# A change to a kernel

A Trainium2 kernel in raw Bass. Each change is traced through the code before it is run; then its result is given, and at the end why.

## The inputs

From the reference program:

~~~python
D_MODEL = 1024
BATCH = 1
SEQ = 512
DEPTH = 1
HEAD_DIM = 64
N_MIX_HEADS = D_MODEL // HEAD_DIM
HEADS_PER_MIXER = N_MIX_HEADS // 4
GROUP_WIDTH = HEADS_PER_MIXER * HEAD_DIM
Q_BLOCK = 128
MOBA_BLOCK = 256
MOBA_TOPK = 3
MLA_Q_RANK = D_MODEL // 4
MLA_KV_RANK = D_MODEL // 8
MLA_NOPE = HEAD_DIM
MLA_ROPE = HEAD_DIM // 2
MLA_V = HEAD_DIM
ROPE_THETA = 10000.0
DILATED_BRANCHES = ((128, 1), (512, 4), (2048, 16))
SWA_WINDOW = 128
SWA_KV_HEADS = 2
SWA_KV_WIDTH = SWA_KV_HEADS * HEAD_DIM
D_FF = 4 * D_MODEL
EPS = 1e-6
NEG = -1e30
COL_WIDTHS = (GROUP_WIDTH, GROUP_WIDTH, GROUP_WIDTH,
              MLA_Q_RANK, MLA_KV_RANK, MLA_ROPE,
              GROUP_WIDTH, GROUP_WIDTH, GROUP_WIDTH,
              GROUP_WIDTH, SWA_KV_WIDTH, SWA_KV_WIDTH)
IN_COLS = sum(COL_WIDTHS)
DEPTH_2 = 2
GRID_W = 64
CTX_LEN = 256
N_MIXERS = 4
NEG_INF = -1e30
F32 = jnp.float32
HY_ORDER = 2
HY_SHORT = 3
HY_EMB = 33
HY_FFN = 64
HY_FAST_DECAY = 0.3
HY_SLOW_DECAY = 1.5
SW_HQ = 16
def setup_inputs(seed=0):
    out = dict(first_inputs(seed))
    for name, value in second_inputs(seed + 1).items():
        if name != "x":
            out[name + "_2"] = value
    return out
def setup_inputs(seed=0):
    import zlib
    import numpy as np
    out = dict(_drawn_inputs(seed))
    spreads = {}
    factors = {'moba_q_g': 8.0,
     'moba_k_g': 8.0,
     'mla_qlat_g': 6.769,
     'mla_kvlat_g': 4.285,
     'mla_q_g': 6.448,
     'mla_k_g': 6.579,
     'dil_q_g': 8.0,
     'dil_k_g': 8.0,
     'swa_q_g': 8.0,
     'swa_k_g': 8.0,
     'swa_sinks': 200.0,
     'group_out_g': 3.55,
     'mlp_norm_g': 3.678,
     'ctx_2': 4.925,
     'ada_b_2': 3.053,
     'norm1_w_2': 8.0,
     'norm2_w_2': 40.684,
     'final_norm_w_2': 24.833,
     'hy_b_in_2': 7.391,
     'hy_short_b_2': 6.934,
     'hy_ffn_b1_2': 3.607,
     'hy_sin_freq_2': 8.0,
     'hy_b_out_2': 64.0,
     'sw_sink_2': 8.0,
     'c_ctx_2': 2.953}
    for name, (base, spread) in spreads.items():
        noise = np.random.default_rng([zlib.crc32(name.encode()), seed]).standard_normal(out[name].shape)
        drawn = base * np.exp(spread * noise) if base else spread * noise
        out[name] = jnp.asarray(drawn.astype(out[name].dtype))
    for name, factor in factors.items():
        out[name] = (out[name] * factor).astype(out[name].dtype)
    return out
~~~

## The kernel

This version passes the check below. Parts that the changes do not touch are left out, as marked.

~~~python
from contextlib import ExitStack
import numpy as np
import concourse.bass as bass
from concourse import mybir
ALU = mybir.AluOpType
ACT = mybir.ActivationFunctionType
F32 = mybir.dt.float32
F32R = mybir.dt.float32r
AX_X = mybir.AxisListType.X
P = 128
D = 1024
KD = D // P
SEQ = 512
CTX = 256
TOK = SEQ + CTX
LT, CT = SEQ // P, CTX // P
# ... lines 17 to 23 left out
N_EXP = 16
CAP_L, CAP_C = 2 * SEQ // N_EXP, 2 * CTX // N_EXP
NS = 3
CW = 512
# ... lines 28 to 54 left out
        self.handle = handle
        self.base = 0
    def at(self, n):
        return n + self.base
class Link:
    def __init__(self, eng, signal, start=0):
        self.eng, self.counter, self.start, self.n = eng, signal, start, 0
# ... lines 62 to 68 left out
        self.core, self.name = core, f"{name}{core.stages}"
        self.mem = ExitStack()
        self.used = []
    def sb(self, name, shape, dt=F32):
        return self.mem.enter_context(self.core.nc.sbuf_tensor(f"{self.name}_{name}", shape, dt))
    def ps(self, name, banks=1):
        return self.mem.enter_context(self.core.nc.psum_tensor(f"{self.name}_{name}", [P, banks * 512], F32))
    def counter(self, name, total):
        s = self.core.counter(name)
        self.used.append((s, total))
        return s
# ... lines 80 to 89 left out
        self.nc, self.ins, self.consts, self.ctx = nc, ins, consts, ctx
        self.counters = {}
        self.stages = 0
        sb = lambda n, s: ctx.enter_context(nc.sbuf_tensor(n, s, F32))
# ... lines 94 to 112 left out
    def counter(self, name):
        if name not in self.counters:
            self.counters[name] = Counter(self.ctx.enter_context(self.nc.semaphore(name)))
        return self.counters[name]
    def col(self, name, i=0, n=None):
        at, size = VEC_AT[name]
# ... lines 119 to 130 left out
        for dst, src in place(self.slot(n)):
# ... lines 132 to 154 left out
def setup_stage(core, mod):
    nc = core.nc
    with Stage(core, "setup") as st:
# ... lines 158 to 160 left out
        with st.run() as block:
            @block.sync
            def _(sp):
# ... lines 164 to 167 left out
                for i, loaded in enumerate(core.first_loaded):
                    part = slice(n * CW * i, n * CW * (i + 1))
# ... lines 170 to 188 left out
class Modulation:
    CHUNKS = 24
    def __init__(self, core, st):
        self.core = core
# ... lines 193 to 198 left out
    def part(self, st, n):
# ... lines 200 to 202 left out
        self.mod, self.core, self.n = mod, mod.core, n
# ... lines 204 to 210 left out
        core, r = self.core, self.first + i
# ... lines 212 to 239 left out
        core, end = self.core, self.first + self.n
# ... lines 241 to 244 left out
MOD_MLA, MOD_NORM_M, MOD_NORM_H, MOD_NORM_E, MOD_NORM_S, MOD_AXIAL, MOD_NORM_F = 5, 3, 4, 4, 2, 4, 2
class NormPart:
    def __init__(self, core, st, streams, fresh=False):
        self.core, self.streams, self.fresh = core, streams, fresh
# ... lines 249 to 265 left out
        core = self.core
# ... lines 267 to 291 left out
        nc, core = self.core.nc, self.core
# ... lines 293 to 312 left out
    def scale(self, dve, i, k):
# ... lines 314 to 316 left out
        return self.core.nc.vector.scalar_tensor_tensor(out=self.core.h[:, k, c0:c0 + n], in0=self.core.x[:, k, c0:c0 + n], scalar=self.gain[:, i, k:k + 1],
                                                        in1=self.spread_to[i][:, 0:n], op0=ALU.mult, op1=ALU.mult)
def norm_stage(core, name, streams, mod=None, mod_chunks=0, fresh=False, out=None):
    nc = core.nc
    h = core.h
    with Stage(core, name) as st:
        norm = NormPart(core, st, streams, fresh)
        scaled = st.counter("norm_scaled", KD * len(streams))
        part = mod.part(st, mod_chunks) if mod else None
# ... lines 326 to 366 left out
def product_stage(core, name, widths, tokens, tiles, move, by, take, then=None):
# ... lines 368 to 475 left out
def residual_stage(core, name, gate=None):
# ... lines 477 to 565 left out
def w_in_stage(core, cols, pairs):
# ... lines 567 to 573 left out
    with Stage(core, "w_in") as st:
# ... lines 575 to 625 left out
        with st.run() as block:
# ... lines 627 to 672 left out
            def _(act):
                def take(c, t):
                    act.wait_ge(w_used.handle, w_used.at(KD * (c + 1)))
                    act.wait_ge(rooted.handle, rooted.at(1))
                    nc.scalar.activation(cols[:, t, c * CW:c * CW + widths[c]], acc[(LT * c + t) % NB][:, 0:widths[c]], ACT.Copy,
                                         scale=col[:, 2, t:t + 1]).then_inc(kept["act"].handle, 1)
# ... lines 679 to 684 left out
                for c, width in enumerate(widths):
                    for k in range(KD):
# ... lines 687 to 712 left out
                        if f is not None and f % 2 == 0:
                            act.wait_ge(turned.handle, turned.at(f + 1))
                            act.wait_ge(gained.handle, gained.at(2))
                            nc.scalar.activation(pairs[:, f, :], small[:], ACT.Copy, scale=gain[:, PAIR_GAIN[f]:PAIR_GAIN[f] + 1]).then_inc(pair_kept["act"].handle, 1)
# ... lines 717 to 719 left out
            def _(dve):
# ... lines 721 to 727 left out
                for c, width in enumerate(widths):
                    for k in range(KD):
                        n = KD * c + k
                        if c == 0:
                            dve.wait_ge(h_high.handle, h_high.at(k + 1))
                            nc.vector.scalar_tensor_tensor(out=h_lo[:, k, :], in0=x[:, k, 0:SEQ], scalar=core.col("attn_norm_g", k, 1), in1=h_hi[:, k, :],
                                                           op0=ALU.mult, op1=ALU.subtract).then_inc(h_low.handle, 1)
                        dve.wait_ge(w_high.handle, w_high.at(n + 1))
                        nc.vector.tensor_tensor(w_lo[:, n % BUFS, 0:width], by_k(core.slot(n0 + c), width)[:, k, :], w_hi[:, n % BUFS, 0:width],
                                                ALU.subtract).then_inc(w_low.handle, 1)
# ... lines 738 to 776 left out
def mla_stage(core, cols, q, kf, v, turned_qk, mod, tables):
    nc, ins = core.nc, core.ins
    with Stage(core, "mla") as st:
# ... lines 780 to 788 left out
        pl = st.ps("pl")
        pq = [st.ps(f"pq{i}") for i in range(2)]
        pk = [st.ps(f"pk{i}") for i in range(2)]
        part = mod.part(st, MOD_MLA)
# ... lines 793 to 813 left out
        with st.run() as block:
            @block.sync
            def _(sp):
# ... lines 817 to 822 left out
                for dst, src in tables.loads:
                    sp.dma_start(dst, src).then_inc(tables.loaded.handle, 16)
# ... lines 825 to 856 left out
            def _(act):
# ... lines 858 to 866 left out
                for t in range(LT):
# ... lines 868 to 871 left out
                    nc.scalar.activation(v[:, t], up[:, :, HD:2 * HD], ACT.Copy, scale=root).then_inc(k_kept.handle, 1)
                act.wait_ge(q_kept.handle, q_kept.at(LT))
                nc.scalar.activation(square[:], q[:].rearrange("p t h w -> p (t h w)"), ACT.Square, scale=float(MLA_DIM) ** -0.5).then_inc(squared.handle, 1)
# ... lines 875 to 879 left out
                nc.scalar.activation(square[:], kf[:].rearrange("p t h w -> p (t h w)"), ACT.Square, scale=float(MLA_DIM) ** -0.5).then_inc(squared.handle, 1)
# ... lines 881 to 885 left out
                for n in range(0, 2 * HEADS, 2):
                    act.wait_ge(qk_turned.handle, qk_turned.at(n + 1))
                    nc.scalar.activation(turned_qk(n), pq[0][0:MLA_DIM, :], ACT.Copy, scale=MLA_DIM ** -0.5 if n < HEADS else 1.0).then_inc(qk_kept[0].handle, 1)
# ... lines 889 to 893 left out
            def _(dve):
                link = Link(dve, chain)
                for j, g in enumerate((core.col("mla_qlat_g", 0, 1), core.col("mla_qlat_g", 1, 1), core.col("mla_kvlat_g"))):
                    dve.wait_ge(turned.handle, turned.at(j + 1))
                    nc.vector.tensor_scalar(lat[:, j, :], pl[:], g, None, ALU.mult).then_inc(lat_kept.handle, 1)
# ... lines 899 to 935 left out
def pairs_stage(core, pairs, tables, out):
# ... lines 937 to 940 left out
    with Stage(core, "pairs") as st:
# ... lines 942 to 969 left out
        with st.run() as block:
# ... lines 971 to 1024 left out
            def _(dve):
# ... lines 1026 to 1039 left out
                def copy(d):
                    dve.wait_ge(turned[1].handle, turned[1].at(d + 1))
                    if d >= 2:
                        dve.wait_ge(weighed.handle, weighed.at(d - 1))
                    nc.vector.tensor_copy(pt[:, d % 2, 1, 0:width(d)], ps_t[1][:, 0:width(d)]).then_inc(copied[1].handle, 1)
# ... lines 1045 to 1065 left out
            def _(act):
# ... lines 1067 to 1073 left out
                def copy(d):
                    act.wait_ge(turned[0].handle, turned[0].at(d + 1))
                    if d >= 2:
                        act.wait_ge(weighed.handle, weighed.at(d - 1))
                    nc.scalar.copy(pt[:, d % 2, 0, 0:width(d)], ps_t[0][:, 0:width(d)]).then_inc(copied[0].handle, 1)
                def keep_spread(n):
                    act.wait_ge(spread.handle, spread.at(n + 1))
                    nc.scalar.copy(out[:, pairs[n].tile, :], ps_b[:]).then_inc(spread_kept.handle, 1)
# ... lines 1082 to 1089 left out
def turn_heads_stage(core, name, jobs):
    nc = core.nc
    with Stage(core, name) as st:
        bank = [st.ps(f"bank{i}", 2) for i in range(4)]
# ... lines 1094 to 1096 left out
        with st.run() as block:
# ... lines 1098 to 1107 left out
            def _(act):
                for i, (src, tiles, w, dst, scale) in enumerate(jobs):
                    if by[i] == "act":
                        act.wait_ge(turned.handle, turned.at(i + 1))
                        nc.scalar.activation(dst, bank[i % 4][0:w, 0:tiles * P], ACT.Copy, scale=scale).then_inc(kept["act"].handle, 1)
            @block.vector
            def _(dve):
                for i, (src, tiles, w, dst, scale) in enumerate(jobs):
                    if by[i] == "dve":
                        dve.wait_ge(turned.handle, turned.at(i + 1))
                        nc.vector.tensor_scalar(dst, bank[i % 4][0:w, 0:tiles * P], scale, None, ALU.mult).then_inc(kept["dve"].handle, 1)
def window_stage(core, q, k, v_of, band, sink, out):
# ... lines 1120 to 1126 left out
    with Stage(core, "window") as st:
# ... lines 1128 to 1131 left out
        part = st.sb("part", [P, 2, 2])
# ... lines 1133 to 1166 left out
        with st.run() as block:
# ... lines 1168 to 1238 left out
            def _(dve):
                def bias_far(d):
# ... lines 1241 to 1246 left out
                    for h in range(2):
                        nc.vector.tensor_tensor_reduce(s[:, d % 3, h, 0:CTX], ps_far[h][:, 0:CTX], none[:].to_broadcast([P, CTX]), -1.0,
                                                       low[:, 2 * n + h:2 * n + h + 1], ALU.add, ALU.min, part[:, d % 2, h:h + 1]).then_inc(far_topped.handle, 1)
                def bias_near(d):
# ... lines 1251 to 1254 left out
                    for h in range(2):
                        dve.wait_ge(far_topped.handle, far_topped.at(2 * d + h + 1))
                        nc.vector.tensor_tensor_reduce(s[:, d % 3, h, CTX:CTX + w], ps_near[h][:, 0:w], band[:, (lo - i + 1) * P:(hi - i + 1) * P], -1.0,
                                                       part[:, d % 2, h:h + 1], ALU.add, ALU.min, top[:, n, i, h:h + 1]).then_inc(topped.handle, 1)
# ... lines 1259 to 1291 left out
            def _(act):
                def exp(d):
                    n, i = step[d]
                    for h in range(2):
                        act.wait_ge(topped.handle, topped.at(2 * d + h + 1))
                        row = s[:, d % 3, h, 0:width(d)]
                        nc.scalar.activation(row, row, ACT.Exp, bias=top[:, n, i, h:h + 1], scale=-1.0, accum_out=total[:, n, i, h:h + 1]).then_inc(raised.handle, 1)
# ... lines 1299 to 1302 left out
                def copy(d):
                    if d >= 2:
                        act.wait_ge(weighed.handle, weighed.at(d - 1))
                    for h in range(2):
                        act.wait_ge(turned[h].handle, turned[h].at(d + 1))
                        nc.scalar.copy(pt[:, d % 2, h, 0:4 * P], ps_t[h][:]).then_inc(copied[h].handle, 1)
                def keep_spread(n):
                    act.wait_ge(spread.handle, spread.at(n + 1))
                    nc.scalar.copy(out[:, n, 0:SEQ], ps_b[:]).then_inc(spread_kept.handle, 1)
# ... lines 1312 to 1319 left out
def group_norm_stage(core, o):
    nc = core.nc
    G = 4
    with Stage(core, "groups") as st:
# ... lines 1324 to 1334 left out
        with st.run() as block:
# ... lines 1336 to 1339 left out
            def _(act):
                for g in range(G):
                    nc.scalar.activation(square[:, 2 * g, :], o[:, 2 * g, :], ACT.Square, scale=2.0).then_inc(squared[0].handle, 1)
# ... lines 1343 to 1411 left out
        for at, v_at, table, tile in ((A_Q, A_V, tables.moba, 0), (C_Q, C_V, tables.dil, 4)):
# ... lines 1413 to 1428 left out
TURNS = D // QC
# ... lines 1430 to 1439 left out
def hyena_stage(core, gate):
# ... lines 1441 to 1451 left out
    with Stage(core, "hyena") as st:
# ... lines 1453 to 1474 left out
        ctx = [st.ps(f"ctx{i}") for i in range(2)]
# ... lines 1476 to 1501 left out
        gated = st.counter("hy_gated", 2 * TURNS)
# ... lines 1503 to 1517 left out
        def await_item(eng, it, what, n):
            eng.wait_ge(ip_done.handle, ip_done.at(items.index((it, what, n)) + 1))
# ... lines 1520 to 1531 left out
        with st.run() as block:
            @block.sync
            def _(sp):
                core.used = n0 + 3 * TURNS
                for dst, src in ((net_z, core.consts["filter_z"]), (net_w1[:], ins["hy_ffn_w1_2"]), (net_w2[:], ins["hy_ffn_w2_2"]),
                                 (net_col[:, 0:1], ins["hy_ffn_b1_2"].unsqueeze(1)), (net_col[:, 1:2], ins["hy_ffn_b2_2"].unsqueeze(1)),
                                 (net_col[:, 2:3], ins["hy_sin_freq_2"][0].unsqueeze(1)), (net_col[:, 3:4], ins["hy_sin_freq_2"][1].unsqueeze(1))):
                    sp.dma_start(dst, src).then_inc(net_loaded.handle, 16)
# ... lines 1540 to 1554 left out
            def _(pe):
# ... lines 1556 to 1622 left out
                def outwards(it):
                    n = n0 + 4 + 3 * it if it < TURNS - 1 else n0 + 3 * TURNS - 1
                    core.await_chunk(pe, n)
                    pe.wait_ge(gated.handle, gated.at(it * 2 + 2))
# ... lines 1627 to 1649 left out
                for it in range(TURNS):
# ... lines 1651 to 1671 left out
                    pe.wait_ge(gated.handle, gated.at(it * 2 + 1))
# ... lines 1673 to 1707 left out
            def _(act):
                def keep_even(it, m0, e0):
                    for s in range(6):
                        act.wait_ge(sp_done.handle, sp_done.at(spec_at(it, m0 + s)))
                        act.wait_ge(sp_free.handle, sp_free.at(4 + spec_at(it, m0 + s - 2)))
                        nc.scalar.copy(even[:, s % 2, :], spec[(m0 + s) % 4][:, 0:QC]).then_inc(even_kept.handle, 1)
# ... lines 1714 to 1720 left out
                def weights_high(it, i):
                    if i in (0, 4):
                        core.await_chunk(act, chunk(it, i))
                    for half in range(2):
# ... lines 1725 to 1730 left out
                        nc.scalar.copy(w_hi[:, (2 * i + half) % W_BUFS], piece(core.slot(chunk(it, i)), i, 4 * half, 4)).then_inc(w_high.handle, 1)
                def keep_projection(it, i):
# ... lines 1733 to 1738 left out
                    nc.scalar.activation(raw(i)[:, SEQ + 3:UP - 1], bc[:, 0:CTX], ACT.Identity, bias=b).then_inc(raw_kept.handle, 1)
                    if i + 2 < NP:
                        weights_high(it, i + 2)
                def centre(it, i):
                    at = (i // 2) * KD + 2 * it + i % 2
                    act.wait_ge(raw_kept.handle, kept_at(it - 1, i))
                    nc.scalar.activation(u[:, i, 0:UP - 2], raw(i)[:, 1:UP - 1], ACT.Identity, bias=core.col("hy_short_b_2", at, 1),
                                         scale=core.col("hy_short_w_2", 24 + at, 1)).then_inc(centred.handle, 1)
                def turn_filters_round(it):
                    act.wait_ge(win_loaded.handle, win_loaded.at(64 * (it + 1)))
                    nc.scalar.activation(w3[64:P, :, 1, :], w3[64:P, :, 0, :], ACT.Identity, scale=-1.0).then_inc(turned_round.handle, 1)
                weights_high(-1, 0)
                for k in range(KD):
                    nc.scalar.copy(h_hi[:, k, :], h[:, k, :]).then_inc(h_high.handle, 1)
                weights_high(-1, 1)
                for i in range(NP):
# ... lines 1755 to 1757 left out
                    if i in (1, 3):
                        layer = i // 2
                        act.wait_ge(net_reduced.handle, net_reduced.at(layer + 1))
                        nc.scalar.activation((net_h1, h2[0:64])[layer], net_arg, ACT.Sin).then_inc(net_bent.handle, 1)
# ... lines 1762 to 1764 left out
                nc.scalar.copy(h2[64:P, SEQ + 1:TOK], h2[0:64, SEQ + 1:TOK]).then_inc(repeated.handle, 1)
# ... lines 1766 to 1769 left out
                for it in range(TURNS):
# ... lines 1771 to 1788 left out
                    if full:
# ... lines 1790 to 1794 left out
                        act.wait_ge(gated.handle, gated.at(it * 2 + 2))
# ... lines 1796 to 1798 left out
            def _(dve):
                link = Link(dve, chain)
                def weights_low(it, i, half):
                    dve.wait_ge(w_high.handle, w_high.at((it + 1) * 2 * NP + 2 * i + half + 1))
                    n = chunk(it, i)
                    nc.vector.tensor_tensor(piece(core.slot_low(n), i, 4 * half, 4), piece(core.slot(n), i, 4 * half, 4), w_hi[:, (2 * i + half) % W_BUFS],
                                            ALU.subtract).then_inc(w_low.handle, 1)
# ... lines 1806 to 1837 left out
                def gates(it, o):
                    for j in range(2):
# ... lines 1840 to 1852 left out
                        else:
                            last.then_inc(gated.handle, 1)
                            dve.wait_ge(gated.handle, gated.at(it * 2 + o + 1))
# ... lines 1856 to 1863 left out
                def add_out(it, j):
# ... lines 1865 to 1869 left out
                    nc.vector.scalar_tensor_tensor(out=x[:, j, SEQ:TOK], in0=bc[:, 0:CTX], scalar=gate[1][:, j:j + 1], in1=x[:, j, SEQ:TOK], op0=ALU.mult, op1=ALU.add).then_inc(ip_dve.handle, 1)
                def sine_argument(layer):
                    dve.wait_ge(net_done.handle, net_done.at(layer + 1))
# ... lines 1873 to 1883 left out
                for k in range(KD):
                    dve.wait_ge(h_high.handle, h_high.at(k + 1))
                    nc.vector.tensor_tensor(h_lo[:, k, :], h[:, k, :], h_hi[:, k, :], ALU.subtract).then_inc(h_low.handle, 1)
# ... lines 1887 to 1910 left out
                for it in range(TURNS):
# ... lines 1912 to 1946 left out
                    for j in range(KD):
                        add_out(it, j)
                        if it + 1 < TURNS - 1 and j < 2:
                            weights_low(it + 1, j, 0)
                            weights_low(it + 1, j, 1)
                        if full and 2 <= j < 5:
# ... lines 1953 to 1959 stand in the diff
    E = N_EXP
    W, C0 = (3 * E, 2 * E) if ctx else (E, 0)
    with Stage(core, "route") as st:
        tok_hi = st.sb("tok_hi", [P, LT, D], F32R)
        tok_lo = st.sb("tok_lo", [P, LT, D], F32R)
# ... lines 1965 to 1967 left out
        pick_l = st.sb("pick_l", [P, LT, E, CAP_L], F32R)
        assert core.reserved == (1 if ctx else 0)
        if ctx:
            lent = core.slot(core.used + NS - 1)
            own_gates = lent[0:2 * E, 0:D]
            tok_ctx_hi, tok_ctx_lo = ([sp_l[:, 4 * i + 2 * t:4 * i + 2 * t + 2, :].rearrange("p a n -> p (a n)") for t in range(CT)] for i in range(2))
            pick_c = st.sb("pick_c", [P, CT, E, CAP_C], F32R)
            gated_c = lent[:, D:D + CT * E * CAP_C].rearrange("p (t e s) -> p t e s", t=CT, e=E)
        else:
            own_gates = st.sb("own_gates", [2 * E, D])
# ... lines 1978 to 1983 left out
        aff_parts = st.sb("aff_parts", [P, LT, 2, E], F32R)
        top = st.sb("top", [P, tiles])
        total = st.sb("total", [P, tiles])
# ... lines 1987 to 1993 stand in the diff
        bank = [st.ps(f"bank{i}") for i in range(4)]
        halves = [(t, j) for t in range(tiles) for j in range(2)]
        home = bank + bank + [pr[:, 512:1024], pr[:, 0:512], pl, pr[:, 512:1024]]
# ... lines 1997 to 2017 left out
        gathered = st.counter("route_gathered", ng)
        kept = [st.counter("route_kept_act", ng // 2), st.counter("route_kept_dve", ng // 2)]
# ... lines 2020 to 2026 stand in the diff
        spread_kept = [st.counter("route_spread_act", len(scatters) // 2), st.counter("route_spread_dve", len(scatters) // 2)]
        chain = st.counter("dve_chain", 0)
        spans = [(0, SEQ)] + ([(SEQ, CTX)] if ctx else [])
# ... lines 2030 to 2032 left out
        with st.run() as block:
            @block.sync
            def _(sp):
                sp.dma_start(router[:, :, 0:E], ins["moe_router_2"][layer].rearrange("(k p) e -> p k e", p=P)).then_inc(loaded.handle, 16)
                sp.dma_start(number[:], core.consts["slot_number"]).then_inc(loaded.handle, 16)
                if not ctx:
                    for i, (_, e, half) in enumerate(KEPT_DOWN):
                        w = ins["moe_down"][layer * N_EXP + e, half].rearrange("p (c q n) -> p c q n", c=4, n=CTX)
# ... lines 2041 to 2044 left out
                        for c in range(4):
                            sp.dma_start(kept_down(core, i, c, kept_own), w[:, c]).then_inc(kept_loaded.handle, 16)
            @block.gpsimd
            def _(pool):
                nc.gpsimd.memset(router[:, :, E:2 * E], 0.0)
                nc.gpsimd.memset(aff[:], 0.0)
                nc.gpsimd.memset(unit[:], 1.0)
                nc.gpsimd.memset(one[0:W, :], 1.0).then_inc(cleared.handle, 1)
            @block.tensor
            def _(pe):
# ... lines 2055 to 2096 left out
                for t in range(LT):
                    last = nc.tensor.transpose(pa[:, t * W:(t + 1) * W], pos[0:W, t * P:(t + 1) * P], core.ident[0:W, 0:W])
# ... lines 2099 to 2113 left out
                for c in range(2):
                    for t in range(LT):
                        last = nc.tensor.matmul(pr[0:2 * E, c * 512:(c + 1) * 512], aff_parts[:, t].rearrange("p a e -> p (a e)"),
                                                pick_l[:, t, 8 * c:8 * c + 8, :].rearrange("p e s -> p (e s)"), start=(t == 0), stop=(t == LT - 1))
# ... lines 2118 to 2120 left out
                for i in range(nl, ng):
                    pe.wait_ge(kept[i % 2].handle, kept[i % 2].at((i - 4) // 2 + 1))
                    for t in range(CT):
# ... lines 2124 to 2140 stand in the diff
                d, c, s = gathers[i]
                if s == "l":
                    return xe_l[:, 8 * c:8 * c + 8, d, :], bank[i % 4][:].rearrange("p (e s) -> p e s", s=CAP_L)
                return xe_c[:, :, d, :], bank[i % 4][:].rearrange("p (e s) -> p e s", s=CAP_C)
            def place(i):
                s, j = scatters[i]
                return (sp_l[:, j, :], bank[i % 4][:]) if s == "l" else (sp_c[:, j, :], bank[i % 4][:, 0:CTX])
            @block.scalar
            def _(act):
                def high(i):
# ... lines 2151 to 2153 left out
                    nc.scalar.copy(dst[:, j * 512:(j + 1) * 512], home[i][:, 0:512]).then_inc(tok_kept.handle, 1)
# ... lines 2155 to 2162 left out
                nc.scalar.copy(aff_parts[:, :, 0, :], aff[:, :, 0:E]).then_inc(aff_high.handle, 1)
# ... lines 2164 to 2166 left out
                for i in range(0, ng, 2):
                    act.wait_ge(gathered.handle, gathered.at(i + 1))
                    dst, src = keep(i)
                    nc.scalar.copy(dst, src).then_inc(kept[0].handle, 1)
                    if ctx and i == 6:
                        high(11)
                act.wait_ge(gates_found.handle, gates_found.at(1))
                for odd in range(2):
# ... lines 2175 to 2180 stand in the diff
                    nc.scalar.copy(dst, src).then_inc(spread_kept[0].handle, 1)
            @block.vector
            def _(dve):
                def low(i):
                    t, j = halves[i]
                    dve.wait_ge(tok_kept.handle, tok_kept.at(i + 1))
                    hi, lo = (tok_hi[:, t], tok_lo[:, t]) if t < LT else (tok_ctx_hi[t - LT], tok_ctx_lo[t - LT])
                    o = slice(j * 512, (j + 1) * 512)
                    nc.vector.tensor_tensor(lo[:, o], home[i][:, 0:512], hi[:, o], ALU.subtract).then_inc(tok_split.handle, 1)
# ... lines 2190 to 2200 left out
                logits = pl[:, 0:tiles * E].rearrange("p (t e) -> p t e", e=E)
                link(nc.vector.tensor_reduce(top[:], logits, AX_X, ALU.max))
                nc.vector.tensor_tensor(soft[:], logits, top[:].unsqueeze(2).to_broadcast([P, tiles, E]), ALU.subtract).then_inc(shifted.handle, 1)
# ... lines 2204 to 2207 left out
                if ctx:
                    nc.vector.tensor_tensor(aff[:, 0:CT, C0:C0 + E], soft[:, LT:tiles, :], total[:, LT:tiles].unsqueeze(2).to_broadcast([P, CT, E]), ALU.mult)
# ... lines 2210 to 2214 left out
                src = sel
                for r in range(CAP_L // 8):
# ... lines 2217 to 2219 left out
                    src = work
# ... lines 2221 to 2231 left out
                nc.vector.tensor_tensor(aff_parts[:, :, 1, :], aff[:, :, 0:E], aff_parts[:, :, 0, :], ALU.subtract).then_inc(aff_split.handle, 1)
# ... lines 2233 to 2238 left out
                for i in range(1, ng, 2):
# ... lines 2240 to 2244 left out
                    dst, src = keep(i)
                    nc.vector.tensor_copy(dst, src).then_inc(kept[1].handle, 1)
                    if ctx and i == 9:
                        low(11)
                if ctx:
                    for t in range(CT):
                        last = nc.vector.tensor_tensor(gated_c[:, t], pick_c[:, t].bitcast(F32), aff_of("c", t).unsqueeze(2).to_broadcast([P, E, CAP_C]), ALU.mult)
                    last.then_inc(gated.handle, 1)
# ... lines 2253 to 2256 left out
                for i in range(1, len(scatters), 2):
                    dve.wait_ge(spread.handle, spread.at(i + 1))
                    dst, src = place(i)
                    nc.vector.tensor_copy(dst, src).then_inc(spread_kept[1].handle, 1)
                n_links.append(link.n)
        st.used = [(s, n) if s is not chain else (chain, n_links[0]) for s, n in st.used]
# ... lines 2263 to 2274 left out
def kept_down(core, i, c, own):
# ... lines 2276 to 2278 left out
    if n < 6:
        return core.h[:].rearrange("p k n -> p (k n)")[:, D * n:D * (n + 1)].rearrange("p (q n) -> p q n", n=CTX)
    return core.x[:, 4 * (n - 6):4 * (n - 5), SEQ:TOK]
def expert_chunks(core, layer, ctx):
    def place(what, e, i):
        w = core.ins[f"moe_{what}"]
        return lambda slot: [(slot[:], w[layer * N_EXP + e, i])]
    return [place(*c) for c in ring_order(ctx)]
SCATTER_TWO = (("gu", 2), ("down", 0), ("down", 1))
def scatter_plan(ctx, spare, more):
    plan, ready = [], []
    last = len(EXPERT_ORDER) - 1
    owner = {}
    def bank(banks):
        b = min(banks, key=lambda b: owner.get(b, -1))
        owner[b] = len(plan)
        return b
    for n, (what, e, i) in enumerate(EXPERT_ORDER):
        ready = [(wait - 1, item) for wait, item in ready]
        for _ in range(2 if (what, i) in SCATTER_TWO else 0) if ctx else range(1):
            if ready and ready[0][0] <= 0 and n != last:
                plan.append((n, *ready.pop(0)[1], bank(spare)))
        if what == "down" and i == DOWN_CHUNKS - 1:
            if e % 2 == 1:
                ready += [(2, ("l", e // 2, d)) for d in range(KD)]
            if ctx and e % 4 == 3:
                ready += [(2, ("c", e // 4, d)) for d in range(KD)]
# ... lines 2306 to 2312 stand in the diff
    E = N_EXP
    at = {item: n for n, item in enumerate(ring_order(ctx))}
    streams = ("l", "c") if ctx else ("l",)
    with Stage(core, "experts") as st:
        if not ctx:
            st.sb("kept_own", [P, 4, D])
        act_l = st.sb("act_l", [P, FH])
        hid_l = st.sb("hid_l", [P, FH])
        turn_l = st.sb("turn_l", [P, 4, 2, CAP_L])
        if ctx:
            act_c = st.sb("act_c", [P, FQ])
# ... lines 2324 to 2329 stand in the diff
        pg_l, pu_l, py_l, pt = st.ps("pg_l"), st.ps("pu_l"), st.ps("py_l"), st.ps("pt")
        if ctx:
            pg_c, pu_c, py_c = st.ps("pg_c"), st.ps("pu_c"), st.ps("py_c")
            banks, spare, more = [st.ps("psc"), pt, pg_l, pu_l, pg_c, pu_c], [0, 1], [2, 3, 4, 5]
        else:
            banks, spare, more = [st.ps(f"psc{i}") for i in range(3)] + [pg_l, pu_l], [0, 1, 2], [3, 4]
# ... lines 2336 to 2341 left out
        y_kept = {s: st.counter(f"ex_y_kept_{s}", E) for s in streams}
        y_seen = st.counter("ex_y_seen", E)
        y_rested = st.counter("ex_y_rested", E)
# ... lines 2345 to 2350 stand in the diff
                return
            eng.wait_ge(core.freed.handle, n0 + at[item] + 1)
        def scattered_of(s, group):
            return scattered.at(place[s, group, KD - 1] + 1)
        with st.run() as block:
# ... lines 2356 to 2361 left out
            def _(pe):
                def gate_up(e, i):
                    w = core.slot(n0 + at["gu", e, i])[:].rearrange("p (k m n) -> p k m n", k=2, m=2)
                    some = [(kk, m) for kk in range(2) for m in range(2)]
                    def lat():
                        for kk, m in some:
                            k = 2 * i + kk
                            for half in range(2):
                                last = nc.tensor.matmul((pg_l, pu_l)[m][64 * half:64 * half + 64, :], xe_l[:, e, k, :], w[:, kk, m, FH * half:FH * (half + 1)],
# ... lines 2371 to 2408 left out
                def turn_lat(e):
                    pe.wait_ge(hid_made["l"].handle, hid_made["l"].at(e + 1))
                    if ctx:
                        here = [j for j, item in enumerate(plan) if item[4] == 1 and item[0] < at["gu", e + 1, 0] ] if e + 1 < E else [j for j, item in enumerate(plan) if item[4] == 1 and item[0] < at["down", e, 0]]
# ... lines 2413 to 2419 left out
                def turn_ctx(e):
                    pe.wait_ge(hid_made["c"].handle, hid_made["c"].at(e + 1))
                    pe.wait_ge(turn_kept["l"].handle, turn_kept["l"].at(e + 1))
                    for c in range(2):
# ... lines 2424 to 2433 stand in the diff
                    before = [j for j in range(m) if plan[j][4] == bank]
                    if before:
                        pe.wait_ge(added.handle, added.at(before[-1] + 1))
                    if s == "l":
                        for part in (y_high, y_low):
# ... lines 2439 to 2445 stand in the diff
                    if (what, e, i) in at:
                        core.await_chunk(pe, n0 + at[what, e, i])
                    else:
                        pe.wait_ge(kept_loaded.handle, kept_loaded.at(16 * 4 * len(KEPT_DOWN)))
                    if what == "gu":
# ... lines 2451 to 2458 left out
                    else:
                        if i == 0:
# ... lines 2461 to 2464 left out
                            for s in streams:
                                pe.wait_ge(turn_kept[s].handle, turn_kept[s].at(e + 1))
                                if e:
                                    pe.wait_ge(y_kept[s].handle, y_kept[s].at(e))
                            if e:
                                pe.wait_ge(y_rested.handle, y_rested.at(e))
# ... lines 2471 to 2475 left out
            def _(act):
                def silu(e):
                    await_used(act, ("gu", e, GU_CHUNKS - 1))
# ... lines 2479 to 2485 left out
                def keep_turned(e):
                    act.wait_ge(turned["l"].handle, turned["l"].at(e + 1))
                    nc.scalar.copy(turn_l[:].rearrange("p c h s -> p (c h s)"), pt[:]).then_inc(turn_kept["l"].handle, 1)
                    if ctx:
                        act.wait_ge(turned["c"].handle, turned["c"].at(e + 1))
                        nc.scalar.copy(turn_c[:].rearrange("p c q s -> p (c q s)"), pt[:, 0:FQ]).then_inc(turn_kept["c"].handle, 1)
                def keep_y(e):
                    await_used(act, ("down", e, DOWN_CHUNKS - 1))
                    if e:
                        act.wait_ge(y_rested.handle, y_rested.at(e))
                    nc.scalar.copy(y_whole[:], py_l[:]).then_inc(y_seen.handle, 1)
                    act.wait_ge(y_seen.handle, y_seen.at(e + 1))
                    if e >= 4:
                        act.wait_ge(scattered.handle, scattered_of("l", e // 2 - 2))
                    rows = slice((e % 2) * CAP_L, (e % 2 + 1) * CAP_L)
                    nc.scalar.copy(y_high[rows, e // 2 % 2, 0:FH], y_whole[0:CAP_L, :])
# ... lines 2502 to 2512 stand in the diff
                        keep_y(e - 1)
                    keep_turned(e)
                keep_y(E - 1)
            @block.vector
            def _(dve):
                def product(e):
                    for s in streams:
# ... lines 2520 to 2523 left out
                        if s == "l":
                            nc.vector.scalar_tensor_tensor(out=v, in0=a, scalar=gate_rows[:, e:e + 1], in1=u, op0=ALU.mult, op1=ALU.mult).then_inc(hid_made[s].handle, 1)
                        else:
                            nc.vector.tensor_tensor(v, a, u, ALU.mult).then_inc(hid_made[s].handle, 1)
                def rest_of_y(e):
                    dve.wait_ge(y_seen.handle, y_seen.at(e + 1))
                    if e >= 4:
                        dve.wait_ge(scattered.handle, scattered_of("l", e // 2 - 2))
                    rows = slice((e % 2) * CAP_L, (e % 2 + 1) * CAP_L)
                    for half in range(2):
# ... lines 2534 to 2539 stand in the diff
                        dve.wait_ge(added.handle, added.at(m - KD + 1))
                    c0, n, j = (0, SEQ, 0) if s == "l" else (SEQ, CTX, 1)
                    nc.vector.scalar_tensor_tensor(out=x[:, d, c0:c0 + n], in0=banks[bank][:, 0:n], scalar=gate[j][:, d:d + 1], in1=x[:, d, c0:c0 + n],
                                                   op0=ALU.mult, op1=ALU.add).then_inc(added.handle, 1)
                m = 0
                for n, (what, e, i) in enumerate(EXPERT_ORDER):
                    if what == "gu" and i == GU_CHUNKS - 1:
# ... lines 2547 to 2552 stand in the diff
def moe(core, layer, ctx, gate):
    with Stage(core, "moe") as st:
# ... lines 2555 to 2568 stand in the diff
    with Stage(core, "axial") as st:
        rope = st.sb("rope", [P, 2, LT, 32])
        tmp = [st.sb(f"tmp{i}", [P, 4, H, 32]) for i in range(2)]
# ... lines 2572 to 2574 left out
        part = ada.part(st, MOD_AXIAL)
        with st.run() as block:
# ... lines 2577 to 2583 left out
            def _(pe):
                for i in range(MOD_AXIAL):
                    part.step(pe, i)
            @block.scalar
            def _(act):
                for i in range(MOD_AXIAL):
                    part.keep_row(act, i)
# ... lines 2591 to 2617 left out
        lat, both = list(range(LT)), list(range(LT + CT))
# ... lines 2619 to 2631 left out
        at = layer * 48 + i * KD
# ... lines 2633 to 2653 left out
        core = Core(nc, ins, consts, ctx)
# ... lines 2655 to 2765 left out
    for (name, _), part in zip((row for rows in VEC_ROWS for row in rows), cols):
        at, n = VEC_AT[name]
# ... lines 2768 to 2810 left out
~~~

## The check

Each version is built for the chip and then run in the instruction-level simulator with its race detector on. The run must end, and the outputs must be finite and agree with the reference within bounds. A version can fail by a data race, a semaphore race, a deadlock, NaN or inf, wrong values, a read of memory that it has not written, or a refusal by the build. The simulator fills memory that was never written with NaN and refuses most reads of bytes that still belong to an earlier tile.

## Change 1, to the kernel above

~~~diff
--- before.py
+++ after.py
@@ -1953,7 +1953,7 @@
                             convolve(it + 1, j)
                 links.append(link.n)
         st.used = [(s, n) if s is not chain else (chain, links[0]) for s, n in st.used]
-def route_stage(core, layer, ctx, xe_l, xe_c, sp_l, sp_c, gate_rows, kept_loaded, kept_own):
+def route_stage(core, layer, ctx, xe_l, xe_c, sp_l, sp_c, gate_rows, gate_c, kept_loaded, kept_own):
     nc, ins = core.nc, core.ins
     tiles = LT + (CT if ctx else 0)
     cols = tiles * P
@@ -1987,7 +1987,7 @@
         best = st.sb("best", [W, 8])
         at = st.sb("at", [P, LT, W])
         warm = st.sb("warm", [1, 1])
-        unit = st.sb("unit", [2 * E, 1])
+        unit = st.sb("unit", [P, 1])
         pl = st.ps("logits")
         pr = st.ps("by_expert", 2)
         pa = st.ps("places")
@@ -2020,7 +2020,7 @@
         gated = st.counter("route_gated", 1) if ctx else None
         gates_met = st.counter("route_gates_met", 1)
         gates_owned = st.counter("route_gates_owned", 1)
-        gates_found = st.counter("route_gates_found", 1)
+        gates_found = st.counter("route_gates_found", 2 if ctx else 1)
         gates_kept = st.counter("route_gates_kept", 4)
         scatters = [("l", j) for j in range(E // 2)] + ([("c", j) for j in range(E // 4)] if ctx else [])
         spread = st.counter("route_spread", len(scatters))
@@ -2124,17 +2124,22 @@
                         gather(i, t)
                 pe.wait_ge(gates_owned.handle, gates_owned.at(1))
                 for j in range(E // 2):
-                    last = nc.tensor.matmul(pl[:, j:j + 1], own_gates[:, j * P:(j + 1) * P], unit[:], start=True, stop=True)
+                    last = nc.tensor.matmul(pl[:, j:j + 1], own_gates[:, j * P:(j + 1) * P], unit[0:2 * E], start=True, stop=True)
                 last.then_inc(gates_found.handle, 1)
                 for i in (0, 1):
                     pe.wait_ge(kept[i].handle, kept[i].at(ng // 2))
+                if ctx:
+                    pe.wait_ge(gated.handle, gated.at(1))
+                    for j in range(E // 4):
+                        for t in range(CT):
+                            last = nc.tensor.matmul(pl[:, E // 2 + j:E // 2 + j + 1], gated_c[:, t, 4 * j:4 * j + 4, :].rearrange("p e s -> p (e s)"), unit[:],
+                                                    start=(t == 0), stop=(t == CT - 1))
+                    last.then_inc(gates_found.handle, 1)
                 for i, (s, j) in enumerate(scatters):
                     if i >= 4:
                         pe.wait_ge(spread_kept[i % 2].handle, spread_kept[i % 2].at((i - 4) // 2 + 1))
-                    if s == "c" and j == 0:
-                        pe.wait_ge(gated.handle, gated.at(1))
                     for t in range(LT if s == "l" else CT):
-                        src = pick_l[:, t, 2 * j:2 * j + 2, :].bitcast(F32) if s == "l" else gated_c[:, t, 4 * j:4 * j + 4, :]
+                        src = (pick_l[:, t, 2 * j:2 * j + 2, :] if s == "l" else pick_c[:, t, 4 * j:4 * j + 4, :]).bitcast(F32)
                         last = nc.tensor.transpose(bank[i % 4][:, t * P:(t + 1) * P], src.rearrange("p e s -> p (e s)"), core.ident[:])
                     last.then_inc(spread.handle, 1)
             def keep(i):
@@ -2175,6 +2180,9 @@
                     for half in range(2):
                         nc.scalar.copy(gate_rows[64 * half:64 * half + 64, :].rearrange("p (j o) -> p o j", o=2)[:, odd, :],
                                        pl[64 * odd:64 * odd + 64, 0:E // 2]).then_inc(gates_kept.handle, 1)
+                if ctx:
+                    act.wait_ge(gates_found.handle, gates_found.at(2))
+                    nc.scalar.copy(gate_c[:], pl[:, E // 2:E // 2 + E // 4])
                 for i in range(0, len(scatters), 2):
                     act.wait_ge(spread.handle, spread.at(i + 1))
                     dst, src = place(i)
@@ -2306,7 +2314,7 @@
     for _, item in ready:
         plan.append((last, *item, bank(spare + more)))
     return plan
-def experts_stage(core, layer, ctx, xe_l, xe_c, sp_l, sp_c, gate_rows, gate, kept_loaded, kept_own):
+def experts_stage(core, layer, ctx, xe_l, xe_c, sp_l, sp_c, gate_rows, gate_c, gate, kept_loaded, kept_own):
     nc = core.nc
     n0 = core.used
     x = core.x
@@ -2324,6 +2332,8 @@
             hid_c = st.sb("hid_c", [P, FQ])
             turn_c = st.sb("turn_c", [P, 2, 4, CAP_C])
             y_c = st.sb("y_c", [P, 2, D])
+            y_c_high = st.sb("y_c_high", [P, D], F32R)
+            y_c_low = st.sb("y_c_low", [P, D], F32R)
         y_whole = st.sb("y_whole", [P, FH], F32R)
         y_high = st.sb("y_high", [P, 2, D], F32R)
         y_low = st.sb("y_low", [P, 2, D], F32R)
@@ -2345,6 +2355,9 @@
         scattered = st.counter("ex_scattered", len(plan))
         added = st.counter("ex_added", len(plan))
         kept_used = None if ctx else st.counter("ex_kept_used", len(KEPT_DOWN))
+        if ctx:
+            gated_high = st.counter("ex_gated_high", E // 4)
+            gated_low = st.counter("ex_gated_low", E // 4)
         def await_used(eng, item):
             if item not in at:
                 eng.wait_ge(kept_used.handle, kept_used.at(KEPT_DOWN.index(item) + 1))
@@ -2424,10 +2437,11 @@
                         last = nc.tensor.transpose(pt[:, c * P:(c + 1) * P], hid_c[:, c * P:(c + 1) * P], core.ident[:])
                     last.then_inc(turned["c"].handle, 1)
                 def scatter(m, s, group, d, bank):
-                    if d == 0:
-                        pe.wait_ge(y_kept[s].handle, y_kept[s].at((2 if s == "l" else 4) * (group + 1)))
-                        if s == "l":
-                            pe.wait_ge(y_rested.handle, y_rested.at(2 * (group + 1)))
+                    if d == 0 and s == "l":
+                        pe.wait_ge(y_kept[s].handle, y_kept[s].at(2 * (group + 1)))
+                        pe.wait_ge(y_rested.handle, y_rested.at(2 * (group + 1)))
+                    if d == 0 and s == "c":
+                        pe.wait_ge(gated_low.handle, gated_low.at(group + 1))
                     if ctx and bank == 1:
                         e_turned = max(e for e in range(E) if e + 1 == E and plan[m][0] >= at["down", e, 0] or e + 1 < E and plan[m][0] >= at["gu", e + 1, 1])
                         pe.wait_ge(turn_kept["c"].handle, turn_kept["c"].at(e_turned + 1))
@@ -2439,7 +2453,8 @@
                             last = nc.tensor.matmul(banks[bank][:], part[:, group % 2, d * P:(d + 1) * P], sp_l[:, group, :].bitcast(F32R),
                                                     start=(part is y_high), stop=(part is y_low))
                     else:
-                        last = nc.tensor.matmul(banks[bank][:, 0:CTX], y_c[:, group % 2, d * P:(d + 1) * P], sp_c[:, group, :], start=True, stop=True)
+                        for part in (y_c_high, y_c_low):
+                            last = nc.tensor.matmul(banks[bank][:, 0:CTX], part[:, d * P:(d + 1) * P], sp_c[:, group, :], start=(part is y_c_high), stop=(part is y_c_low))
                     last.then_inc(scattered.handle, 1)
                 m = 0
                 for n, (what, e, i) in enumerate(EXPERT_ORDER):
@@ -2502,11 +2517,17 @@
                     nc.scalar.copy(y_high[rows, e // 2 % 2, FH:D], y_whole[CAP_L:P, :]).then_inc(y_kept["l"].handle, 1)
                     if ctx:
                         if e >= 8:
-                            act.wait_ge(scattered.handle, scattered_of("c", e // 4 - 2))
+                            act.wait_ge(gated_low.handle, gated_low.at(e // 4 - 1))
                         rows = slice((e % 4) * CAP_C, (e % 4 + 1) * CAP_C)
                         for q in range(4):
                             last = nc.scalar.copy(y_c[rows, e // 4 % 2, FQ * q:FQ * (q + 1)], py_c[CAP_C * q:CAP_C * (q + 1), 0:FQ])
                         last.then_inc(y_kept["c"].handle, 1)
+                        if e % 4 == 3:
+                            g = e // 4
+                            act.wait_ge(y_kept["c"].handle, y_kept["c"].at(4 * (g + 1)))
+                            if g:
+                                act.wait_ge(scattered.handle, scattered_of("c", g - 1))
+                            nc.scalar.activation(y_c_high[:], y_c[:, g % 2, :], ACT.Copy, scale=gate_c[:, g:g + 1]).then_inc(gated_high.handle, 1)
                 for e in range(E):
                     silu(e)
                     if e:
@@ -2534,6 +2555,12 @@
                         part = slice(64 * half, 64 * half + 64)
                         last = nc.vector.tensor_tensor(y_low[rows, e // 2 % 2, FH * half:FH * (half + 1)], py_l[part, :], y_whole[part, :], ALU.subtract)
                     last.then_inc(y_rested.handle, 1)
+                def rest_of_ctx(g):
+                    dve.wait_ge(gated_high.handle, gated_high.at(g + 1))
+                    if g:
+                        dve.wait_ge(scattered.handle, scattered_of("c", g - 1))
+                    nc.vector.scalar_tensor_tensor(out=y_c_low[:], in0=y_c[:, g % 2, :], scalar=gate_c[:, g:g + 1], in1=y_c_high[:],
+                                                   op0=ALU.mult, op1=ALU.subtract).then_inc(gated_low.handle, 1)
                 def add(m, s, group, d, bank):
                     dve.wait_ge(scattered.handle, scattered.at(m + 1))
                     if m >= KD:
@@ -2547,6 +2574,10 @@
                         product(e)
                     if what == "down" and i == DOWN_CHUNKS - 1:
                         rest_of_y(e)
+                        if ctx and e == E - 1:
+                            rest_of_ctx(e // 4)
+                    if ctx and what == "gu" and i == 0 and e % 4 == 1 and e > 1:
+                        rest_of_ctx(e // 4 - 1)
                     while m < len(plan) and plan[m][0] == n:
                         add(m, *plan[m][1:])
                         m += 1
@@ -2555,14 +2586,15 @@
         xe_l = st.sb("xe_l", [P, N_EXP, KD, CAP_L])
         sp_l = st.sb("sp_l", [P, N_EXP // 2, SEQ], F32R)
         gate_rows = st.sb("gate_rows", [P, N_EXP])
-        sp_c = st.sb("sp_c", [P, N_EXP // 4, CTX]) if ctx else None
+        sp_c = st.sb("sp_c", [P, N_EXP // 4, CTX], F32R) if ctx else None
+        gate_c = st.sb("gate_c", [P, N_EXP // 4]) if ctx else None
         spare = core.h[:].rearrange("p k n -> p (k n)")[:, 0:N_EXP * KD * CAP_C]
         xe_c = spare.rearrange("p (e k s) -> p e k s", e=N_EXP, k=KD) if ctx else None
         kept_loaded = None if ctx else st.counter("moe_kept_loaded", 16 * 4 * len(KEPT_DOWN))
         with core.nc.sbuf_tensor(f"{st.name}_kept_own", [P, 4, D // CTX, CTX], F32) as kept_own:
             pass
-        route_stage(core, layer, ctx, xe_l, xe_c, sp_l, sp_c, gate_rows, kept_loaded, kept_own)
-        experts_stage(core, layer, ctx, xe_l, xe_c, sp_l, sp_c, gate_rows, gate, kept_loaded, kept_own)
+        route_stage(core, layer, ctx, xe_l, xe_c, sp_l, sp_c, gate_rows, gate_c, kept_loaded, kept_own)
+        experts_stage(core, layer, ctx, xe_l, xe_c, sp_l, sp_c, gate_rows, gate_c, gate, kept_loaded, kept_own)
 def axial_rope_stage(core, cols, ada, band):
     nc = core.nc
     H = 20
~~~

### Trace

1. Diff in order.
 - `route_stage` gains the argument `gate_c`.
 - `unit` grows from [32,1] to [128,1].
 - `gates_found` totals 2 with ctx.
 - PE slices `unit[0:2 * E]`, waits for `gated`, and makes four 1-column sums in `pl` columns 8..11. The spread transposes read `pick_c` instead of `gated_c`.
 - ACT copies `pl[:, 8:12]` to `gate_c`.
 - `experts_stage` gains `y_c_high`, `y_c_low` (F32R, [128,1024]), `gated_high` and `gated_low` (total 4 each).
 - The "c" scatter waits on `gated_low` and becomes two F32R matmuls.
 - ACT's `keep_y` has a new guard and writes `y_c_high`. DVE gets `rest_of_ctx`, called at three gu points and at the end.
 - `moe` makes `sp_c` F32R and adds `gate_c` [128,4].

2. Operands of the new sums. `gated_c[:, t, 4*j:4*j+4, :]` is [128, 4*32] = 128 columns of F32, `unit[:]` is [128,1], and the output is [128,1] at column 8+j. Pool writes all of `unit` with `memset(unit[:], 1.0)`, whose later neighbour increments `cleared`. PE's wait on `cleared` is not printed, but `unit` was already a PE operand. Each j runs t=0 with start and t=1 with stop before the next j. The Trainium skill's PSUM page says a `first_mm` matmul clears written bits of the bank, not data, so columns 0..7 and earlier sums keep their values. The sum over tokens of pick times affinity is the gate of a slot; partition (e%4)*32+slot matches the `y_c` rows `(e % 4) * CAP_C`.

3. Who orders `gated_c`? DVE writes both t and `last.then_inc(gated.handle, 1)`; PE waits `gated.at(1)` before the first new matmul. The removed wait inside the scatter loop sat later on the same queue, so it is covered. `pick_c` is read by PE earlier for the gathers (and by DVE before `gated`), hence written; `.bitcast(F32)` matches the use of `pick_l`.

4. Is the `pl` bank shared at the wrong moment? PE increments `gates_found` to 1 after columns 0..7. ACT then makes four copies from `pl[64*odd:..., 0:8]`, each incrementing `gates_kept`. PE goes on to `kept[0] >= 12`, `kept[1] >= 12` (ng = 16+8 = 24) and `gated >= 1`, then writes columns 8..11 of that bank. ACT's last `kept[0]` increment precedes its four copies, so it does not prove them finished, and no printed PE line waits on `gates_kept`. Bytes are disjoint, so no value is destroyed. The skill's PSUM page warns that collisions are per bank and quadrant, disjoint columns included, so this stays a real exposure.

5. The same place by time. ACT's copies are 8 columns wide, around (172+8)/1.2 = 150 ns each, 0.6 µs in all, starting after copy i=22. PE must await DVE's i=23 copy and then two [128,512] products, each over 0.5 µs. An actual overlap is unlikely on this schedule, although no semaphore forbids it. ACT's read of columns 8..11 is closed by `gates_found.at(2)`.

6. `gate_c` first reads are in the next stage's block, after the route stage's block ends; ACT reads it on the engine that wrote it. DVE reads it only after `gated_high`, which a later ACT instruction increments.

7. `gated_high` by hand. ACT reaches e=3,7,11,15: four increments, matching the total. For e=3 the wait `y_kept["c"] >= 4` covers the copies just queued, which closes the same-engine read of `y_c`. For e=7, g=1 waits `scattered_of("c", 0)` before overwriting `y_c_high`. `gated_low`: gu chunk 0 of e=5,9,13 gives g=0,1,2; e=15's last down chunk gives g=3. Four again.

8. Overwriting `y_c`. Group 2 reuses parity 0 at e=8..11 and waits `gated_low >= 1`; group 3 at e=12..15 waits `>= 2`. DVE increments after reading the old parity and itself waited for `gated_high`, so ACT's older read is finished too. At e=7 no wait is needed: parity 1 is fresh.

9. Could `rest_of_ctx` block DVE for ever? For g=0 it stands at gu(5,0). It needs ACT's `keep_y(3)`, which follows `silu(4)`; that needs gu(4,last), and `y_rested >= 3` from `rest_of_y(2)`, both earlier. The c items enter the plan behind eight l items after down(3,last). With two items in each of three chunks per expert, those l items take four slots, reaching about gu(6,2), so the first c scatter is near down(5,0), after gu(5,0). DVE therefore makes `gated_low` 1 before any `add` of a c item.

10. Middle and last trips. Group 0's d=7 scatter falls near down(6,0); ACT asks for it in `keep_y(7)`, after `silu(8)`, and DVE at gu(9,0). Capacity is 24 items per four experts and demand is 16+8 = 24, so no backlog grows. At e=15, `rest_of_y(15)` needs `y_seen` 16, made by `keep_y(15)` before its c part; then `rest_of_ctx(3)` needs the high part. Group 2's scatters come before the final flush, and group 3's are in it. No cycle appears; EXPERT_ORDER itself is not printed.

11. Scatter precision and types. `y_c_high` is written as F32R by ACT and `y_c_low` as F32R by DVE; `sp_c` is F32R and written by the two `place` copies. Both matmul operands are F32R, start on high, stop on low. High is the rounded product and low is product minus high, so their sum restores the gated value. The two-input DVE form starts both SBUF inputs at partition 0.

12. Space: 8 KiB per partition is added in experts. Its visible tiles are well below the route stage's 32 KiB of token halves plus 20 KiB of picks; the full total cannot be formed. In route, `unit` costs no more bytes per partition.

13. Weighing. Values, types, counts and buffer reuse close. The riskiest new access is PE's write of `pl[:, 8:12]` beside ACT's reads of columns 0..7: bytes are disjoint, and `pe.wait_ge(gated.handle, gated.at(1))` delays it past the short copies without strictly ordering it. A pass is the likelier forecast, with a bank conflict as the main alternative.

Verdict before the run: it passes the check (chance of passing: 60 in 100).

### Result

The version failed with a data race.

~~~text
PsumBankConflict: PSUM bank conflict (core 0): PE WRITE(route18_logits) and the earlier Activation READ(route18_logits) both use PSUM bank 0, partitions 0-31, and nothing orders them: the earlier instruction is Activation instruction #800 and engine PE is only synchronized with Activation instructions through #798.
Prior Instruction I-11002 : ACT TensorCopy out=[dt.float32@moe17_gate_rows_set+1024:[[16, 64], [2, 8]]] in=[dt.float32@route18_logits_set:[[512, 64], [1, 8]]]  update:S[route_gates_kept]++1
Current Instruction I-10889 :  PE Matmult wait:S[route_gated]>=1 out=[dt.float32@route18_logits_set+8:[[512, 128], [1, 1]]] in=[dt.float32@route18_unit_set:[[1, 128], [1, 1]], dt.float32@ring2_set+1024:[[4096, 128], [1, 128]]] start_tensor_calc=True stop_tensor_calc=False tile_size=(128, 128) tile_position=(0, 0) 
~~~

## Trying a fix

Step 4 found it. PE's first new sum, `route18_logits` offset 8, `S[route_gated]>=1`, meets ACT's #800, the `odd` 0, `half` 1 copy into `gate_rows`; PE knows ACT only through #798. PE must await `gates_kept` 4. No other printed access to `pl` shares the slip.

~~~diff
--- before.py
+++ after.py
@@ -2131,4 +2131,5 @@
                 if ctx:
                     pe.wait_ge(gated.handle, gated.at(1))
+                    pe.wait_ge(gates_kept.handle, gates_kept.at(4))
                     for j in range(E // 4):
                         for t in range(CT):
~~~

All four ACT copies increment `gates_kept`, whose total is 4, so PE's sums follow every read of columns 0 to 7. ACT needs only `gates_found` 1 for them, which PE has already given, so the wait closes no cycle. No count or space total changes. The experts stage has not been shown to run; its `gated_high` and `gated_low` orders and the left-out `EXPERT_ORDER` are the remaining risk, smaller than the evidence for a pass. Chance of passing: 83 in 100.

The patched version passed the check.

The pass confirms that `gates_kept` 4 closes the reported conflict, and shows no second fault under the check; the patched version was not run on a chip. It cures the fault and keeps the whole change, giving up the overlap of the sums with ACT's copies.

## Why change 1 failed

The Trainium skill's PSUM page counts collisions between engines by bank and quadrant, so disjoint columns need an order too. Before the change no printed PE line wrote `pl` in this stage after the first `gates_found` increment, so ACT's reads needed no later wait on PE's side. By that page, an overlap on a chip raises `PSUM_COLLISION` and can corrupt the read. Whether the two overlap in time there is not shown.

The trace in hindsight. Step 4 reached the exact pair: "no printed PE line waits on `gates_kept`". Step 5 discarded it by durations: "An actual overlap is unlikely on this schedule, although no semaphore forbids it". Step 13 then forecast a pass. An estimate cannot close a step that asks for an order.

The estimate was also incomplete. It started ACT's copies "after copy i=22", but they also wait for `gates_found.at(1)`. PE gives that increment only after `pe.wait_ge(gates_owned.handle, gates_owned.at(1))` and eight matmuls. Should `kept` and `gated` be met before those eight matmuls are done, PE would go straight from that increment to the new writes just as ACT starts reading. No printed wait forbids this; the line that increments `gates_owned` is left out.

Step 13's "delays it past the short copies" therefore does not follow from the code.

To carry over. When a change adds an access to a PSUM bank and quadrant that another engine also reads or writes, find what orders the two, such as a semaphore wait. Disjoint columns and estimated durations do not order the two.
